# Two-block hybrid transformer with retention, convolutions, attention, MLP and expert-choice experts

A Trainium2 kernel in Tile, and a series of changes to it. Each change is traced through the code, then its result is given.

The kernel runs 1024 tokens of width 1024 through two blocks and keeps intermediate rows in DRAM tiles between phases. Weights stream in as raw units from `raw_ring`, are split by `split` into a high and a low F32R part in a `W` slot, and are consumed by three-pass matmuls that accumulate in PSUM banks `B0` to `B5`. In the expert phase, each of sixteen experts gathers 128 rows of `hf_d`, transposes them into `xT`, forms `hh` and its transposed `hres`, and, except for the last, adds the gated result `yy` into `x3_d` by an accumulating scatter; the last expert is added on chip through a one-hot matmul. Nearly every SBUF tile names its slot by a tag with `bufs=1`. Tile orders all engines and DMAs by the tracked accesses, and a tile gets its slot when the earlier holder's last reader has finished.

## The inputs

The reference program's inputs, by name, type and shape:

~~~text
x: float32 [1, 1024, 1024]
mem: float32 [1, 256, 1024]
positions: int32 [1, 1024]
norm_mix_w: float32 [1024]
w_in: float32 [1024, 2560]
conv_w: float32 [31, 512]
conv_b: float32 [512]
conv_ln_w: float32 [512]
conv_ln_b: float32 [512]
ret_gn_w: float32 [512]
w_out: float32 [1024, 1024]
norm_xattn_w: float32 [1024]
norm_mem_w: float32 [1024]
xq_w: float32 [1024, 1024]
xkv_w: float32 [1024, 2048]
xo_w: float32 [1024, 1024]
norm_mlp_w: float32 [1024]
mlp_up_w: float32 [1024, 4096]
mlp_down_w: float32 [4096, 1024]
norm_f_w: float32 [1024]
c_2: float32 [1, 1024]
ctx_2: float32 [1, 256, 1024]
c_ctx_2: float32 [1024]
w_ada_2: float32 [1, 1024, 6144]
b_ada_2: float32 [1, 6144]
g_mix_2: float32 [1, 1024]
w_in_2: float32 [1, 1024, 2304]
conv_w_2: float32 [1, 3, 512]
sink_2: float32 [1, 8]
w_out_2: float32 [1, 1024, 1024]
g_ffn_2: float32 [1, 1024]
w_router_2: float32 [1, 1024, 16]
w_gate_2: float32 [1, 16, 1024, 1024]
w_up_2: float32 [1, 16, 1024, 1024]
w_down_2: float32 [1, 16, 1024, 1024]
g_final_2: float32 [1024]
~~~

## The kernel

This version passes the check below. Parts that the changes do not touch are left out, as marked.

~~~python
import math
from contextlib import ExitStack
import numpy as np
import concourse.bass as bass
import concourse.tile as tile
from concourse import mybir
from concourse._compat import with_exitstack
F32 = mybir.dt.float32
F32R = mybir.dt.float32r
BF = mybir.dt.bfloat16
I32 = mybir.dt.int32
U32 = mybir.dt.uint32
AF = mybir.ActivationFunctionType
OP = mybir.AluOpType
AX = mybir.AxisListType
EPS = 1e-6
MLP_CHUNKS = [2, 2] + [4] * 7
D = 1024
S = 1024
HALF = 512
NEG = -1.0e30
INV_FREQ = [1.0, 0.5623413324356079, 0.3162277638912201, 0.17782793939113617,
# ... lines 23 to 27 left out
def tile_kernel(ctx: ExitStack, tc: tile.TileContext, d, out, stop=None, dbg=None):
    nc = tc.nc
    pe, act, dve, pool = nc.tensor, nc.scalar, nc.vector, nc.gpsimd
    cst = ctx.enter_context(tc.tile_pool(name="cst", bufs=1))
    sb = ctx.enter_context(tc.tile_pool(name="sb", bufs=1))
    psum = ExitStack()
    ps = [psum.enter_context(tc.tile_pool(name="psA", bufs=1, space=bass.MemoryType.PSUM))]
    def new_psum(name):
        psum.close()
        ps[0] = psum.enter_context(tc.tile_pool(name=name, bufs=1, space=bass.MemoryType.PSUM))
    ctx.callback(psum.close)
    dr = ctx.enter_context(tc.tile_pool(name="dr", bufs=1, space=bass.MemoryType.DRAM))
    cnt = [0]
    def nm(s):
        cnt[0] += 1
        return f"{s}_{cnt[0]}"
    def R(i, shape, dt=F32, name="r"):
        return sb.tile(shape, dt, tag=f"R{i}", bufs=1, name=nm(name))
    def T(i, shape, dt=F32, name="t"):
        return sb.tile(shape, dt, tag=f"T{i}", bufs=1, name=nm(name))
    def B(i, name="b"):
        return ps[0].tile([128, 512], F32, tag=f"B{i}", bufs=1, name=nm(name))
    class Ring:
        def __init__(self, items):
            self.items, self.n = list(items), 0
        def __call__(self):
            self.n += 1
            return self.items[(self.n - 1) % len(self.items)]
    tn = {}
    def tiny(shape, role=None, ring=32):
        n = tn.get(role, 0)
        tn[role] = n + 1
        return sb.tile(shape, F32, tag=f"y{role or ''}{n % ring}", bufs=1, name=nm("y"))
    ident = cst.tile([128, 128], F32, name="ident")
    with tc.high_priority(offset=4500):
        nc.sync.dma_start(ident, d["ident"])
    small = cst.tile([128, 216], F32, name="small")
    with tc.high_priority(offset=4000):
        nc.sync.dma_start(small, d["small"])
    kc = cst.tile([128, 40], F32, name="kc")
    nc.sync.dma_start(kc, d["kconst"])
    convw = small[:, 0:124].rearrange("p (c w) -> p c w", c=4)
    convb = small[:, 124:128]
    convw2 = small[:, 128:140].rearrange("p (c w) -> p c w", c=4)
    cvec = small[:, 140:156]
    g_in, g_x, g_mlp, g_mem, g_mix, g_ffn = (small[:, 156 + 8 * i:164 + 8 * i] for i in range(6))
# ... lines 74 to 79 left out
    def bcast(t, src, n):
        nc.sync.dma_start(t, bass.AP(tensor=src.tensor, offset=src.offset, ap=[[0, 128], [1, n]]))
        return t
    def bc(i, src, n=1024):
        return bcast(R(i, [128, n], name="bc"), src, n)
    def split(hi, lo, src):
        act.activation(hi, src, AF.Copy)
        dve.tensor_sub(lo, src, hi.bitcast(F32))
    raw_ring = [Ring([("raw", i) for i in range(3)])]
    w_ring = [Ring(range(5))]
    def raw_unit(src):
        pre, i = raw_ring[0]()
        raw = sb.tile([128, 1024], F32, tag=f"{pre}{i}", bufs=1, name=nm("raw"))
        nc.sync.dma_start(raw, src)
        return raw
    def wunits(src, i0, n, ahead=1500):
        res = []
        with tc.high_priority(offset=ahead):
            for u in range(i0, i0 + n):
                raw = raw_unit(src[u])
                w = sb.tile([128, 2, 1024], F32R, tag=f"W{w_ring[0]()}", bufs=1, name=nm("w"))
                split(w[:, 0, :], w[:, 1, :], raw)
                res.append(w)
        return res
    def mm3(out_, l, r, first, last):
        pe.matmul(out_, l[0], r[0], start=first, stop=False)
        pe.matmul(out_, l[0], r[1], start=False, stop=False)
        pe.matmul(out_, l[1], r[0], start=False, stop=last)
    def tm_part(p, lhs, units, k0, first, last):
        n = 2 * len(units)
        for k in range(n):
            w = units[k // 2]
            o = (k % 2) * 512
            mm3(p, lhs(k0 + k), (w[:, 0, o:o + 512], w[:, 1, o:o + 512]), first and k == 0, last and k == n - 1)
    def tm_block(p, lhs, units):
        tm_part(p, lhs, units, 0, True, True)
    def fm_block(p, unit, rhs, n=512):
        for k in range(8):
            mm3(p[:, :n], (unit[:, 0, k * 128:(k + 1) * 128], unit[:, 1, k * 128:(k + 1) * 128]),
                rhs(k), k == 0, k == 7)
    def rsqrt_of(ss, scale, n=1, eps=EPS):
        v = tiny([128, n])
        dve.tensor_scalar(v, ss, scale, eps, op0=OP.mult, op1=OP.add)
        s = tiny([128, n])
        act.activation(s, v, AF.Sqrt)
        r = tiny([128, n])
        dve.reciprocal(r, s)
        a = tiny([128, n])
        dve.tensor_mul(a, r, r)
        dve.tensor_mul(a, a, v)
        dve.tensor_scalar(a, a, -0.5, 1.5, op0=OP.mult, op1=OP.add)
        r2 = tiny([128, n])
        dve.tensor_mul(r2, r, a)
        return r2
    junk = cst.tile([128, 1024], BF, name="junk")
    def sumsq(x):
        ss = tiny([128, 1])
        act.activation(junk, x, AF.Square, accum_out=ss)
        return ss
    def row_rstd(x):
        return rsqrt_of(sumsq(x), 1.0 / D)
    def unit_rows(x):
        dve.tensor_scalar(x, x, row_rstd(x), None, op0=OP.mult)
        return x
    def scaled(dst, x, r, gain):
        dve.scalar_tensor_tensor(dst, x, r, gain, op0=OP.mult, op1=OP.mult)
        return dst
    tmod = Ring([4, 5, 7])
    def evac_split(hi, lo, p, gain=None, shift=None):
        if gain is None:
            act.activation(hi, p, AF.Copy)
            dve.tensor_sub(lo, p, hi.bitcast(F32))
        elif shift is None:
            act.activation(hi, p, AF.Copy, scale=gain)
            dve.scalar_tensor_tensor(lo, p, gain, hi.bitcast(F32), op0=OP.mult, op1=OP.subtract)
        else:
            n = p.shape[-1]
            f = T(tmod(), [128, n], name="mod")
            act.activation(f, p, AF.Identity, scale=gain, bias=shift)
            dve.tensor_copy(hi, f)
            dve.tensor_sub(lo, f, hi.bitcast(F32))
    def col(c, k):
        return None if c is None else c[:, k:k + 1]
    def to_fm(xs, regs, banks, name="hT", gain=None, shift=None):
        res = []
        for k, reg in enumerate(regs):
            p = B(banks(), "ptT")
            for j, x in enumerate(xs):
                pe.transpose(p[:, j * 128:(j + 1) * 128], x[:, k * 128:(k + 1) * 128], ident)
            h = R(reg, [128, 2, 512], F32R, name=name)
            evac_split(h[:, 0, :], h[:, 1, :], p, col(gain, k), col(shift, k))
            res.append(h)
        return res
    def fm_pairs(xs, regs, banks, gain, shift=None):
        res = []
        for kp in range(4):
# ... lines 176 to 187 left out
        return res
    def pair_rhs(hP, sl):
        def f(k):
            h = hP[k // 2]
            return (h[:, k % 2, 0, sl], h[:, k % 2, 1, sl])
        return f
    def fm_one(x, regs, banks, parts=(0, 1), res=None, gain=None, shift=None):
        res = {} if res is None else res
        for kp in parts:
            p = B(banks(), "pt1")
            for kk in range(4):
                k = 4 * kp + kk
                pe.transpose(p[:, kk * 128:(kk + 1) * 128], x[:, k * 128:(k + 1) * 128], ident)
            h = R(regs[kp], [128, 2, 512], F32R, name="x1T")
            if gain is None:
                evac_split(h[:, 0, :], h[:, 1, :], p)
            else:
                f = T(tmod(), [128, 512], name="mod")
                for kk in range(4):
                    k, cs_ = 4 * kp + kk, rows(kk)
                    act.activation(f[:, cs_], p[:, cs_], AF.Identity, scale=col(gain, k), bias=col(shift, k))
                dve.tensor_copy(h[:, 0, :], f)
                dve.tensor_sub(h[:, 1, :], f, h[:, 0, :].bitcast(F32))
            res[kp] = h
        def f(k):
            h = res[k // 4]
            o = (k % 4) * 128
            return (h[:, 0, o:o + 128], h[:, 1, o:o + 128])
        return f, res
    def tile_of(hT, t):
        half, j = divmod(t, 4)
        def f(k):
            h = hT[half][k]
            return (h[:, 0, j * 128:(j + 1) * 128], h[:, 1, j * 128:(j + 1) * 128])
        return f
    def half_of(hT, half):
        def f(k):
            h = hT[half][k]
            return (h[:, 0, :], h[:, 1, :])
        return f
    def rows(t, n=1):
        return slice(t * 128, (t + n) * 128)
    def dbg_store(name, ap, src):
        if dbg is not None and name in dbg:
            nc.gpsimd.dma_start(dbg[name][ap], src)
    def load(t, src):
        nc.sync.dma_start(t, src)
        return t
    def store(dst, t):
        nc.sync.dma_start(dst, t)
    def dram(shape, name, dt=F32):
        return dr.tile(shape, dt, name=name)
    H = {0: list(range(0, 8)), 1: list(range(8, 16))}
# ... lines 241 to 251 left out
    pos_i = cst.tile([128, 8], I32, name="pos_i")
    load(pos_i, d["positions"])
    posf = cst.tile([128, 8], F32, name="posf")
# ... lines 255 to 259 left out
    TWO_PI = 2 * math.pi
# ... lines 261 to 263 left out
    MAGIC = 12582912.0
    def turns(k, a, unit):
        dve.tensor_scalar(k, a, 1.0 / (TWO_PI * unit), MAGIC, op0=OP.mult, op1=OP.add)
        dve.tensor_scalar(k, k, MAGIC, unit, op0=OP.subtract, op1=OP.mult)
    def less(a, k, c):
        dve.scalar_tensor_tensor(a, k, -c, a, op0=OP.mult, op1=OP.add)
# ... lines 270 to 316 left out
    for t in range(8):
# ... lines 318 to 322 left out
        A = T(4 + 2 * (t % 2), [128, 512], name="rotA")
# ... lines 324 to 328 left out
        A = A.rearrange("p (g h f) -> p g h f", g=16, h=2)
# ... lines 330 to 336 left out
    def v_tile(t):
        p = B(pv_ring(), "v")
        tm_block(p, tile_of(hT, t), uv)
        r2 = T(tr2(), [128, 512], name="vt")
        act.activation(r2, p, AF.Copy)
        store(v_d[t], r2)
    M = load(R(21, [128, 8, 128], name="M"), d["decay"].rearrange("p (h i) -> p h i", h=8))
# ... lines 344 to 347 left out
    def retention(t):
# ... lines 349 to 352 left out
        qr = load(R(4 + t % 2, [128, 2, 512], name="qr"), qr_d[t])
        qkt, rg = qr[:, 0, :], qr[:, 1, :]
        vt = load(T(t % 2, [128, 512], name="vl"), v_d[t])
        p = B(2, "qkT")
        for b in range(4):
            pe.transpose(p[:, b * 128:(b + 1) * 128], qkt[:, b * 128:(b + 1) * 128], ident)
        qkT = qkTs[0][:, t % 2, :]
        act.activation(qkT, p, AF.Copy)
        for hh in range(4):
            hs = slice(32 * hh, 32 * hh + 32)
            act.activation(qbd[hs, :, hh, :], p[hs, 0:256].rearrange("p (b i) -> p b i", b=2), AF.Copy)
        PT = []
        for b in range(2):
            p = B(3 + b, "sc")
            pe.matmul(p, qkT[:, (2 + b) * 128:(3 + b) * 128], qbd[:, b].rearrange("p h i -> p (h i)"), start=True, stop=True)
            pf = T(2 + b, [128, 512], name="pf")
# ... lines 369 to 371 left out
        for b in range(2):
            p = B(3 + b, "yin")
            for q in range(2):
                ps_ = slice(q * 256, (q + 1) * 256)
                pe.matmul(p[:, ps_], vt[:, rows(2 * b + q)], PT[b][:, ps_], start=True, stop=True)
            pv = p.rearrange("p (q h i) -> p q h i", q=2, h=2)
            for r in range(2):
                act.activation(yF[64 * r:64 * r + 64, 2 * b:2 * b + 2, :], pv[64 * r:64 * r + 64, :, r, :], AF.Copy)
        p = B(2, "yT")
        for q in range(4):
            pe.transpose(p[:, q * 128:(q + 1) * 128], yF[:, q, :], ident)
        yt = T(5, [128, 8, 64], name="yt")
        p3 = p.rearrange("p (h e) -> p h e", h=8)
        if t > 0:
# ... lines 386 to 390 left out
            dve.tensor_mul(yx, px.rearrange("p (h e) -> p h e", h=8), xi[:, :, None].to_broadcast([128, 8, 64]))
            dve.tensor_add(yt, p3, yx)
        else:
            dve.tensor_copy(yt, p3)
        if t < 7:
            kz = T(6, [128, 8, 32], name="kz")
# ... lines 397 to 400 left out
            for b in range(2):
                vs = slice(b * 256, (b + 1) * 256)
                pe.matmul(p[:, vs], kzf[:, rows(b)], vt[:, vs], start=True, stop=True)
            p4 = p.rearrange("p (b h e) -> p b h e", b=2, h=4)
            for hh in range(4):
                hs = slice(32 * hh, 32 * hh + 32)
                act.activation(kvm[hs, :, hh, :], p4[hs, :, hh, :], AF.Copy)
            if t == 0:
                dve.tensor_copy(St, kvm.rearrange("p b h e -> p (b h e)"))
            else:
                for b in range(2):
                    vs = slice(b * 256, (b + 1) * 256)
                    dve.scalar_tensor_tensor(St[:, vs], St[:, vs], g128[:, b:b + 1], kvm[:, b].rearrange("p h e -> p (h e)"),
                                             op0=OP.mult, op1=OP.add)
        st = tiny([128, 8, 6], "bst", 1)
        mv = tiny([128, 8, 2], "bmv", 2)
        for h in range(8):
            dve.bn_stats(st[:, h, :], yt[:, h, :])
        for h in range(8):
            dve.bn_aggr(mv[:, h, :], st[:, h, :])
        r = rsqrt_of(mv[:, :, 1], 1.0, n=8)
        for h in range(8):
            dve.tensor_scalar(yt[:, h, :], yt[:, h, :], mv[:, h, 0:1], r[:, h:h + 1], op0=OP.subtract, op1=OP.mult)
        ytf = yt.rearrange("p h e -> p (h e)")
        dve.tensor_mul(ytf, rg, ytf)
        store(yr_d[t], ytf)
    for t in range(8):
        v_tile(t)
    ug = wunits(d["w_in_tm"], 0, 4)
    def rg_tile(t):
        p = B(pv_ring(), "rg")
        tm_block(p, tile_of(hT, t), ug)
        r2 = T(tr2(), [128, 512], name="rg")
        act.activation(r2, p, AF.Silu)
        store(qr_d[t][:, 1, :], r2)
    for t in range(4):
        rg_tile(t)
    for t in range(4):
        retention(t)
        rg_tile(4 + t)
    for t in range(4, 8):
        retention(t)
    H = {0: [0, 1, 2, 3, 8, 9, 10, 11], 1: [4, 5, 6, 7, 12, 13, 14, 15]}
    ptl = Ring([6, 7])
    zr = Ring([0, 1, 2, 3])
    def merged_ret(half):
        yr = [R(17 + 2 * half + i, [128, 2, 512], name="yr") for i in range(2)]
        for j in range(4):
            load(yr[j // 2][:, j % 2, :], yr_d[half * 4 + j])
        return to_fm([yr[j // 2][:, j % 2, :] for j in range(4)], H[half][:4], ptl, name="mT", gain=g_ret)
    def merged_conv(half):
# ... lines 452 to 456 left out
        for j in range(4):
            p = B(ptl(), "yc")
            for c in range(4):
                pe.transpose(p[:, c * 128:(c + 1) * 128], yh[c // 2][:, c % 2, rows(j)], ident)
            st = tiny([128, 6])
            mv = tiny([128, 2])
            dve.bn_stats(st, p)
            dve.bn_aggr(mv, st)
            r = rsqrt_of(mv[:, 1:2], 1.0)
            z = R(zr(), [128, 512], name="z")
            dve.tensor_scalar(z, p, mv[:, 0:1], r, op0=OP.subtract, op1=OP.mult)
            zs.append(z)
        con = []
# ... lines 470 to 483 left out
    for h in range(4):
# ... lines 485 to 488 left out
        kt = R(24 + h, [128, 2, 512], F32R, name="Kt")
        evac_split(kt[:, 0, :], kt[:, 1, :], p)
        Kt.append(kt)
    for nb in range(2):
# ... lines 493 to 502 left out
    def add_out(src, units_src, act_T, tiles, dst_d, name, hxr):
        for nb in range(2):
            uni = wunits(units_src, 4 * nb, 4)
            cs = slice(nb * 512, (nb + 1) * 512)
            for t in tiles:
                x = load(hxr(), src[rows(t), cs])
                p = B(pm(), "wo")
                tm_block(p, tile_of(act_T, t), uni)
                dve.tensor_add(x, p, x)
                store(dst_d[rows(t), cs], x)
                dbg_store(name, (rows(t), cs), x)
    def hx_place():
        return T(hxT(), [128, 512], name="hx")
    def normed(src, half, g, regs, hregs, name):
        xs = []
        for j in range(4):
            x = load(R(regs[j], [128, 1024], name="hin"), src[rows(half * 4 + j), :])
            xs.append(unit_rows(x))
        return to_fm(xs, hregs, pt, name=name, gain=g)
    h1_d = dram([1024, 1024], "h1_d")
    h2_d = dram([1024, 1024], "h2_d")
    HIN = [17, 18, 19, 20]
# ... lines 525 to 529 left out
    def xattn(half):
        oT = []
        for h in range(4):
# ... lines 533 to 541 left out
            for jp in range(2):
# ... lines 543 to 554 left out
                P = T(Pring(), [128, 2, 256], name="P")
# ... lines 556 to 564 left out
            PT = []
# ... lines 566 to 593 left out
    ones = cst.tile([128, 1], F32, name="ones")
    dve.memset(ones, 1.0)
    cs = cst.tile([128, 16], F32, name="cs")
# ... lines 597 to 620 left out
    UT = {0: [16, 21, 22, 23], 1: [17, 18, 19, 20]}
    ch0 = 0
    for ch, fbs in enumerate(MLP_CHUNKS):
# ... lines 624 to 651 left out
        if 1 <= ch < 7:
            mod_group(2 * ch - 2)
            mod_group(2 * ch - 1)
    def row_bc(i, r):
        return bc(i, mod_d[r:r + 1, :])
    def gain_of(i, src, r, tmp):
        a = row_bc(i, r)
        g = bc(tmp, src)
        dve.scalar_tensor_tensor(a, a, 1.0, g, op0=OP.add, op1=OP.mult)
        return a
    wf = bc(32, d["norm_f_w"])
    modc = cst.tile([128, 4, 8], F32, name="modc")
    for i, r in enumerate((1, 0, 7, 6)):
        load(modc[:, i, :], mod_d[r:r + 1, :].rearrange("o (k p) -> p (o k)", k=8))
    for i in (0, 2):
        dve.scalar_tensor_tensor(modc[:, i, :], modc[:, i, :], 1.0, g_mix, op0=OP.add, op1=OP.mult)
    a1, sh1, ca1, csh = (modc[:, i, :] for i in range(4))
    x2_d = dram([1024, 1024], "x2_d")
    hT2 = {}
    Z = [4, 5, 6, 7, 16, 17, 18, 19]
    zs = []
    for t in range(8):
# ... lines 674 to 677 left out
        s2 = sumsq(x)
        r = rsqrt_of(s1, 1.0 / D)
        q2 = tiny([128, 1])
        dve.tensor_mul(q2, r, r)
        dve.tensor_mul(q2, q2, s2)
        r2 = rsqrt_of(q2, 1.0 / D)
        r3 = tiny([128, 1])
        dve.tensor_mul(r3, r, r2)
        z = R(Z[t], [128, 1024], name="z")
        dve.tensor_scalar(z, x, r3, None, op0=OP.mult)
        act.activation(x, x, AF.Copy, scale=r)
        store(x2_d[rows(t), :], x)
        zs.append(z)
# ... lines 691 to 693 left out
    def rotate(dst, p, nh, t):
        pv = p.rearrange("p (g f) -> p g f", f=32)
        A = T(2, [128, nh * 64], name="rA")
        Bt = T(3, [128, nh * 64], name="rB")
        dve.tensor_mul(A.rearrange("p (g f) -> p g f", f=32), pv,
                       rope[:, 0, t, None, :].to_broadcast([128, 2 * nh, 32]))
        dve.tensor_mul(Bt.rearrange("p (g f) -> p g f", f=32), pv,
                       rope[:, 1, t, None, :].to_broadcast([128, 2 * nh, 32]))
        A = A.rearrange("p (h x f) -> p h x f", h=nh, x=2)
# ... lines 703 to 707 left out
    def kv_tile(lhs, uni, t, kdst, vdst):
# ... lines 709 to 717 left out
            rotate(kr, p[:, 0:128], 2, t)
        else:
            act.activation(kr, p[:, 0:128], AF.Copy)
        kd = wk.rearrange("p (h l i e) -> p h l i e", h=2, l=2, i=2)
        kr3 = kr.rearrange("p (h e) -> p h e", h=2)
        for i in range(2):
            act.activation(kd[:, :, 0, i, :], kr3, AF.Copy)
            dve.tensor_sub(kd[:, :, 1, i, :], kr3, kd[:, :, 0, 0, :].bitcast(F32))
        pp = B(pt(), "kT")
        for i in range(4):
            pe.transpose(pp[:, rows(i)], wk[:, rows(i)].bitcast(F32), ident)
        for i in range(4):
            act.activation(kdst[i], pp[:, rows(i)], AF.Copy)
        v2 = vdst.rearrange("p (h l e) -> p h l e", h=2, l=2)
        pv = p[:, 128:256].rearrange("p (h e) -> p h e", h=2)
        evac_split(v2[:, :, 0, :], v2[:, :, 1, :], pv)
    K2 = [R(24 + i, [128, 1024], F32R, name="K2") for i in range(4)]
    K2c = R(22, [128, 4, 256], F32R, name="K2c")
    V2 = [R(i, [128, 4, 256], F32R, name="V2") for i in (23, 20, 21)]
    q_d = [dram([128, 512], f"q_{t}") for t in range(8)]
    def kv_latent(t, uni):
        kv_tile(tile_of(hT2, t), uni, t, [K2[i][:, rows(t)] for i in range(4)], V2[1 + t // 4][:, t % 4, :])
    def q_tile(t, uni):
        p = B(pm(), "q2")
        tm_block(p, tile_of(hT2, t), uni)
        qr = T(t % 2, [128, 512], name="qr")
        rotate(qr, p, 8, t)
        store(q_d[t], qr)
    ukv = wunits(d["w_in2_kv"], 0, 2)
    for t in range(4):
        kv_latent(t, ukv)
    for t in range(2):
        hcT = fm_one(cx[t], [14, 15], pt, gain=ca1, shift=csh)[0]
        kv_tile(hcT, ukv, None, [K2c[:, i, rows(t)] for i in range(4)], V2[0][:, t, :])
    hT2[1] = to_fm(zs[4:], H[1], pt, name="hT2", gain=a1, shift=sh1)
# ... lines 753 to 758 left out
    sink8 = cst.tile([128, 8], F32, name="sink8")
    bcast(sink8, d["sink"], 8)
    nsink = cst.tile([128, 8], F32, name="nsink")
    dve.tensor_scalar(nsink, sink8, -1.0, None, op0=OP.mult)
    wmr = T(7, [128, 512], F32R, name="wmr")
    wm = load(T(8, [128, 512], name="wm"), d["wmask"])
    act.activation(wmr, wm, AF.Copy)
    identr = wmr[:, 384:512]
    at_d = [dram([512, 512], f"at_{h}") for h in range(2)]
    new_psum("psB")
    PO = Ring([5])
    PTB = Ring([6, 7])
    pT = Ring([(0, 1), (2, 3)])
    w_ring[0] = Ring(range(4))
    PW = sb.tile([128, 3, 640], F32, tag="W4", bufs=1, name="PW")
    def p_place(kv, i):
        if kv == 0:
            return R(28 + i, [128, 640], name="P2")
        return R(18, [128, 640], name="P2") if i == 3 else PW[:, i, :]
    def attention(t):
        qt = load(T(6, [128, 512], name="qt"), q_d[t])
        qT = R([19, 32][t % 2], [128, 4, 2, 128], F32R, name="qT2")
        p = B(PTB(), "q2T")
        for i in range(4):
            pe.transpose(p[:, rows(i)], qt[:, rows(i)], ident)
        p4 = p.rearrange("p (h i) -> p h i", h=4)
        for r in range(2):
            src = p4[64 * r:64 * r + 64, :, :]
            act.activation(qT[0:64, :, r, :], src, AF.Copy)
            dve.tensor_sub(qT[64:128, :, r, :], src, qT[0:64, :, r, :].bitcast(F32))
        qT = qT.rearrange("p h r i -> p (h r) i")
        lo, hi = max(t - 1, 0), min(t + 1, 7)
        nl = (hi - lo + 1) * 128
        m0 = 0 if t > 0 else 128
        for kv in range(2):
            Pl = []
            for hp in range(2):
                sm = tiny([128, 4, 2])
                nmx = tiny([128, 2])
                h0 = 4 * kv + 2 * hp
                for jj in range(2):
                    h = h0 + jj
                    s2 = ps[0].tile([128, 1024], F32, tag=f"D{jj}", bufs=1, name=nm("s2"))
                    pc, pl, sc = s2[:, 256:512], s2[:, 512:512 + nl], s2[:, 256:512 + nl]
                    pe.matmul(pl, identr, wmr[:, m0:m0 + nl], start=True, stop=False)
                    for l in range(2):
                        pe.matmul(pl, qT[:, h, :], K2[2 * kv + l][:, lo * 128:lo * 128 + nl],
                                  start=False, stop=(l == 1))
                    for l in range(2):
                        pe.matmul(pc, qT[:, h, :], K2c[:, 2 * kv + l, :], start=(l == 0), stop=(l == 1))
                    mx = tiny([128, 1])
                    dve.tensor_reduce(mx, sc, axis=AX.X, op=OP.max)
                    dve.scalar_tensor_tensor(nmx[:, jj:jj + 1], mx, -0.125, nsink[:, h:h + 1], op0=OP.mult, op1=OP.min)
                    P = p_place(kv, 2 * hp + jj)
                    act.activation(P[:, :256 + nl], sc, AF.Exp, bias=nmx[:, jj:jj + 1], scale=0.125,
                                   accum_out=sm[:, 0, jj:jj + 1])
                    Pl.append(P)
                dve.tensor_add(sm[:, 2, :], sink8[:, h0:h0 + 2], nmx)
                act.activation(sm[:, 1, :], sm[:, 2, :], AF.Exp)
                rs = tiny([128, 2])
                dve.tensor_add(rs, sm[:, 0, :], sm[:, 1, :])
                dve.reciprocal(rs, rs)
                for jj in range(2):
                    P = Pl[2 * hp + jj]
                    dve.tensor_scalar(P[:, :256 + nl], P[:, :256 + nl], rs[:, jj:jj + 1], None, op0=OP.mult)
            nkb = 2 + (hi - lo + 1)
            po = B(PO(), "o2")
            for kb in range(nkb):
                p = B(PTB(), "P2T")
                for i in range(4):
                    pe.transpose(p[:, rows(i)], Pl[i][:, rows(kb)], ident)
                i0, i1 = pT()
                ph, pl_ = T(i0, [128, 512], F32R, name="P2h"), T(i1, [128, 512], F32R, name="P2l")
                evac_split(ph, pl_, p)
                vt = kb if kb < 2 else 4 + lo + kb - 2
                vv = V2[vt // 4][:, vt % 4, kv * 128:(kv + 1) * 128]
# ... lines 835 to 840 left out
            cor = T(4, [128, 512], name="cor")
            act.activation(cor[64:128, :], po[64:128, :], AF.Copy)
            att = T(5, [128, 512], name="att")
            dve.tensor_add(att[0:64, :], po[0:64, :], cor[64:128, :])
            ao = at_d[t // 4][kv * 256:(kv + 1) * 256, rows(t % 4)].rearrange("(h e) i -> e h i", h=4)
            store(ao, att[0:64, :].rearrange("p (h i) -> p h i", h=4))
    for t in range(8):
        attention(t)
    c_d = {}
    pmc = Ring([0])
    for c in range(4):
        uni = wunits(d["w_in2_fm"], 3 * c, 3)
        uc = R(16, [128, 1024], name="u2")
        yc = R(17, [128, 1024], name="y2")
        for half in range(2):
            sl = slice(half * HALF, (half + 1) * HALF)
            g = T(8, [128, 512], name="cg")
            p = B(pmc(), "cg")
            fm_block(p, uni[0], half_of(hT2, half))
            act.activation(g, p, AF.Copy)
            p = B(pmc(), "hv")
            fm_block(p, uni[1], half_of(hT2, half))
            dve.tensor_mul(uc[:, sl], p, g)
        dve.tensor_scalar(yc, uc, convw2[:, c, 1:2], None, op0=OP.mult)
        dve.scalar_tensor_tensor(yc[:, 1:], uc[:, :1023], convw2[:, c, 0:1], yc[:, 1:], op0=OP.mult, op1=OP.add)
        dve.scalar_tensor_tensor(yc[:, :1023], uc[:, 1:], convw2[:, c, 2:3], yc[:, :1023], op0=OP.mult, op1=OP.add)
        c_d[c] = dram([128, 1024], f"c_{c}")
        for half in range(2):
            sl = slice(half * HALF, (half + 1) * HALF)
            p = B(pmc(), "bg")
            fm_block(p, uni[2], half_of(hT2, half))
            dve.tensor_mul(yc[:, sl], p, yc[:, sl])
            store(c_d[c][:, sl], yc[:, sl])
    w_ring[0] = Ring(range(5))
    new_psum("psC")
    gt1 = row_bc(16, 2)
    a2 = gain_of(17, d["g_ffn"], 4, 32)
    sh2 = row_bc(32, 3)
    x3_d = dram([1024, 1024], "x3_d")
    hf_d = dram([1024, 1024], "hf_d")
    wr = T(8, [128, 8, 16], name="wr")
    aff = T(7, [128, 4, 48], name="aff")
    dve.memset(aff, 0.0)
    load(wr, d["w_router"].rearrange("p (k e) -> p k e", k=8))
    modc2 = cst.tile([128, 2, 8], F32, name="modc2")
    for i, r in enumerate((4, 3)):
        load(modc2[:, i, :], mod_d[r:r + 1, :].rearrange("o (k p) -> p (o k)", k=8))
    dve.scalar_tensor_tensor(modc2[:, 0, :], modc2[:, 0, :], 1.0, g_ffn, op0=OP.add, op1=OP.mult)
    p = B(7, "lb")
    for k in range(8):
        pe.matmul(p[:, :16], modc2[:, 1, k:k + 1].to_broadcast([128, 128]), wr[:, k, :], start=(k == 0), stop=(k == 7))
    lbias = cst.tile([128, 16], F32, name="lbias")
    act.activation(lbias, p[:, :16], AF.Copy)
    dve.tensor_mul(wr, wr, modc2[:, 0, :, None].to_broadcast([128, 8, 16]))
    pw = Ring([0, 1, 2, 3])
# ... lines 896 to 899 left out
    def mixed(half):
# ... lines 901 to 913 left out
        for nb in range(2):
            uni = wunits(d["w_out2_tm"], 4 * nb, 4)
            for j in range(4):
# ... lines 917 to 919 left out
                tm_block(p, tile_of(m2, t), uni)
                sl = slice(nb * 512, (nb + 1) * 512)
                g = T(gtr(), [128, 512], name="gated")
                dve.tensor_mul(g, p, gt1[:, sl])
                dve.tensor_add(x[:, sl], g, x[:, sl])
                if nb == 0:
                    continue
                fT = R(fTr(), [128, 8, 128], name="x3T")
                for b in range(2):
                    p = B(pr_(), "x3T")
                    for i in range(4):
                        pe.transpose(p[:, rows(i)], x[:, rows(4 * b + i)], ident)
                    act.activation(fT[:, 4 * b:4 * b + 4, :].rearrange("p k i -> p (k i)"), p, AF.Copy)
                pl = B(pr_(), "lg")
                for k in range(8):
                    pe.matmul(pl[:, :16], fT[:, k, :], wr[:, k, :], start=(k == 0), stop=(k == 7))
                r = row_rstd(x)
                dve.scalar_tensor_tensor(af[:, j, :], pl[:, :16], r, lbias, op0=OP.mult, op1=OP.add)
                store(x3_d[rows(t), :], x)
                dbg_store("x3", (rows(t), slice(0, 1024)), x)
                scaled(x, x, r, a2)
                dve.tensor_add(x, x, sh2)
                store(hf_d[rows(t), :], x)
        mx = tiny([128, 4])
        dve.tensor_reduce(mx, af, axis=AX.X, op=OP.max)
        dve.tensor_sub(af, af, mx[:, :, None].to_broadcast([128, 4, 16]))
        act.activation(af, af, AF.Exp)
        sm = tiny([128, 4])
        dve.tensor_reduce(sm, af, axis=AX.X, op=OP.add)
        dve.reciprocal(sm, sm)
        dve.tensor_mul(af, af, sm[:, :, None].to_broadcast([128, 4, 16]))
# ... lines 951 to 956 left out
    for j in range(4):
        pe.transpose(p[:48, rows(j)], aff[:, j, :], ident)
    act.activation(aT, p[:48, :], AF.Copy)
    top = T(5, [48, 3, 128], name="top")
    G, Iu, If = top[:, 0, :], top[:, 1, :].bitcast(U32), top[:, 2, :]
    for r in range(16):
        sl = slice(8 * r, 8 * r + 8)
        dve.max(G[:, sl], aT)
        dve.max_index(Iu[:, sl], G[:, sl], aT)
        if r < 15:
            dve.match_replace(out=aT, in_to_replace=G[:, sl], in_values=aT, imm_value=-1.0)
    dve.tensor_scalar(If, Iu, kc[:48, 38:39], None, op0=OP.add)
    p = B(4, "GT")
    pe.transpose(p[:, 0:48], G, ident[:48, :48])
# ... lines 971 to 973 left out
    A = gi[:, :, 0, :]
    p = B(5, "rev")
    pe.matmul(p[:, :96], anti, gi.rearrange("p a h e -> p (a h e)"), start=True, stop=True)
    bd = T(1, [128, 2, 3, 16], name="bd")
    dve.tensor_copy(bd.rearrange("p a h e -> p (a h e)"), p[:, :96])
    bv = bd[:, :, 2, :]
    GT = cst.tile([128, 16], F32, name="GT")
    IT = cst.tile([128, 16], U32, name="IT")
    pick = T(2, [128, 2, 16], name="pick")
    dve.tensor_sub(pick[:, 1, :], A[:, 1, :], bv[:, 1, :])
    dve.tensor_tensor(pick[:, 0, :], A[:, 0, :], bv[:, 0, :], op=OP.is_ge)
    dve.tensor_mul(pick[:, 1, :], pick[:, 1, :], pick[:, 0, :])
    dve.tensor_add(IT, pick[:, 1, :], bv[:, 1, :])
    dve.tensor_max(GT, A[:, 0, :], bv[:, 0, :])
    it_last = cst.tile([128, 1], F32, name="it_last")
    dve.tensor_add(it_last, pick[:, 1, 15:16], bv[:, 1, 15:16])
    raw_ring[0] = Ring([("R", i) for i in list(range(8, 16)) + list(range(0, 8))] + [("raw", i) for i in range(3)])
    PTB = Ring([6, 7])
    gt2 = row_bc(30, 5)
    pga = Ring([0, 1, 2, 3])
    sar = Ring([0, 1])
    xT = {}
    def gather(e):
        xs = R(16 + e % 2, [128, 1024], name="xs")
        nc.gpsimd.indirect_dma_start(out=xs, out_offset=None, in_=hf_d,
                                     in_offset=bass.IndirectOffsetOnAxis(ap=IT[:, e:e + 1], axis=0))
        b = 18 + 2 * (e % 2)
        xT[e] = fm_one(xs, [b, b + 1], PTB)[0]
    gather(0)
    for e in range(16):
        hh = R(22 + e % 2, [128, 1024], name="hh")
        hreg = [24 + 2 * (e % 2), 25 + 2 * (e % 2)]
        hT_, hres = None, {}
        for nb in range(2):
            sl = slice(nb * 512, (nb + 1) * 512)
            ua = wunits(d["experts"], e * 24 + nb * 8, 4, 1500 if e + nb else 1)
            p = B(pga(), "ga")
            tm_block(p, xT[e], ua)
            sa = T(sar(), [128, 512], name="sa")
            act.activation(sa, p, AF.Silu)
            uu = wunits(d["experts"], e * 24 + nb * 8 + 4, 4)
            p = B(pga(), "up")
            tm_block(p, xT[e], uu)
            dve.tensor_mul(hh[:, sl], p, sa)
            hT_, hres = fm_one(hh, hreg, PTB, parts=(nb,), res=hres)
        if e < 15:
            gather(e + 1)
        yy = R(28 + e % 2, [128, 1024], name="yy")
        pd = [B(4 + nb, "dn") for nb in range(2)]
        for kp in range(2):
            for nb in range(2):
                ud = wunits(d["experts"], e * 24 + 16 + kp * 4 + nb * 2, 2)
                tm_part(pd[nb], hT_, ud, 4 * kp, kp == 0, kp == 1)
        for nb in range(2):
            sl = slice(nb * 512, (nb + 1) * 512)
            dve.scalar_tensor_tensor(yy[:, sl], pd[nb], GT[:, e:e + 1], gt2[:, sl], op0=OP.mult, op1=OP.mult)
        if e < 15:
            nc.gpsimd.indirect_dma_start(out=x3_d, out_offset=bass.IndirectOffsetOnAxis(ap=IT[:, e:e + 1], axis=0),
                                         in_=yy, in_offset=None, compute_op=OP.add)
    gf = bc(16, d["g_final"])
    iota = bc(18, d["iota"])
    hot = R(31, [128, 1024], F32R, name="hot")
    dve.tensor_scalar(hot, iota, it_last, None, op0=OP.is_equal)
    yr = sb.tile([128, 2, 1024], F32R, tag=f"W{w_ring[0]()}", bufs=1, name=nm("yr"))
    for nb in range(2):
        sl = slice(nb * 512, (nb + 1) * 512)
        split(yr[:, 0, sl], yr[:, 1, sl], yy[:, sl])
    pf_ = Ring([6, 7, 0, 1, 2, 3])
    xs = [raw_unit(x3_d[rows(t), :]) for t in range(8)]
    for t in range(8):
        x = xs[t]
        for nb in range(2):
            sl = slice(nb * 512, (nb + 1) * 512)
            p = B(pf_(), "fin")
            for l in range(2):
                pe.matmul(p, hot[:, rows(t)], yr[:, l, sl], start=(l == 0), stop=(l == 1))
            dve.tensor_add(x[:, sl], p, x[:, sl])
        scaled(x, x, row_rstd(x), gf)
        store(out[rows(t), :], x)
def _tm(W, cols):
    K = W.shape[0]
    res = []
    for c0 in cols:
        b = W[:, c0:c0 + 512].reshape(K // 256, 2, 128, 512)
        res.append(np.transpose(b, (0, 2, 1, 3)).reshape(K // 256, 128, 1024))
    return np.ascontiguousarray(np.concatenate(res, 0))
def _fm(W, cols):
    res = []
    for c0 in cols:
        b = W[:, c0:c0 + 128].reshape(-1, 8, 128, 128)
        res.append(np.transpose(b, (0, 2, 1, 3)).reshape(-1, 128, 1024))
    return np.ascontiguousarray(np.concatenate(res, 0))
def _colp(v):
    return np.ascontiguousarray(v.reshape(-1, 128).T)
def _constants():
# ... lines 1069 to 1071 left out
    kc = np.zeros((128, 40), np.float32)
    sc = 32.0 ** -0.5
    kc[:, 0:8] = np.exp(lg[None, :] * (127 - p)[:, None])
    kc[:, 8:16] = np.exp(lg[None, :] * (p + 1)[:, None]) * sc
    for b in range(2):
        kc[:, 16 + b] = np.exp(lg[4 * b + p // 32] * 128)
    for hh in range(4):
        kc[:, 18 + hh] = (p // 32 == hh)
    kc[:, 38] = 512.0 * (p >= 32)
    kc[:, 22:38] = np.array(INV_FREQ, np.float32)[None, :]
# ... lines 1082 to 1084 left out
    M = np.zeros((128, 8, 128), np.float64)
    for hh in range(8):
        M[:, hh, :] = np.where(same, np.exp(lg[hh] * np.abs(i - j)), np.where(j < i, np.exp(lg[hh] * np.maximum(i - j, 0)), 0.0)) * sc
    row = np.repeat(np.arange(16), 64).astype(np.float32)
    col = np.tile(np.arange(64), 16).astype(np.float32)
# ... lines 1090 to 1096 left out
    wm[:, 384:512] = np.eye(128)
    return {"ident": np.eye(128, dtype=np.float32), "iota": np.arange(1024, dtype=np.float32), "anti": np.ascontiguousarray(np.eye(128, dtype=np.float32)[::-1]), "kconst": kc, "rope": rope, "wmask": wm,
            "decay": M.reshape(128, 1024).astype(np.float32)}
def layout(inputs):
# ... lines 1101 to 1124 left out
    W = f["w_in"]
# ... lines 1126 to 1141 left out
    W = f["w_in_2"][0]
# ... lines 1143 to 1157 left out
def build(shapes, stop=None, dbg=None):
    import concourse.bacc as bacc
    nc = bacc.Bacc("TRN2", target_bir_lowering=False, num_devices=1)
    d = {n: nc.dram_tensor(n, s, dt, kind="ExternalInput").ap() for n, (s, dt) in shapes.items()}
    out = nc.dram_tensor("out_0_dram", (S, D), F32, kind="ExternalOutput").ap()
    dd = {n: nc.dram_tensor(n, s, F32, kind="ExternalOutput").ap() for n, s in (dbg or {}).items()}
    with tile.TileContext(nc) as tc:
        tile_kernel(tc, d, out, stop=stop, dbg=dd)
    return nc
def kernel(**inputs):
    from concourse.bass_utils import run_bass_kernel_spmd as _run
    arrays = layout(inputs)
    nc = build({n: (v.shape, mybir.dt.from_np(v.dtype)) for n, v in arrays.items()})
    r = _run(nc, [arrays], core_ids=[0])
    return r.results[0]["out_0_dram"].reshape(1, S, D)
~~~

## The check

Each version is built for the chip and then run in the instruction-level simulator with its race detector on. The run must end, and the outputs must be finite and agree with the reference within bounds. A version can fail by a data race (a PSUM bank conflict among them), a semaphore race, a deadlock, NaN or inf, wrong values, a read of memory that it has not written, or a refusal by the build. The simulator fills memory that was never written with NaN and refuses most reads of bytes that still belong to an earlier tile. Tile gives a tile its slot at its first write; tiles of one tag take their slots in the order in which the code first writes them, while other ready work may be reordered; a deadlock over slots is found when the kernel is built.

## Change 1, to the kernel above

~~~diff
--- before.py
+++ after.py
@@ -1018,7 +1018,7 @@
             hT_, hres = fm_one(hh, hreg, PTB, parts=(nb,), res=hres)
         if e < 15:
             gather(e + 1)
-        yy = R(28 + e % 2, [128, 1024], name="yy")
+        yy = R(17, [128, 1024], name="yy")
         pd = [B(4 + nb, "dn") for nb in range(2)]
         for kp in range(2):
             for nb in range(2):
~~~

The change places every expert's `yy` in `R17` instead of alternating it between `R28` and `R29`. Two things are to be checked: whether each `yy` and the odd-numbered `xs` tiles of `gather`, which also use `R17`, are first written in an order that lets each be released before the next needs the slot, and whether the last `yy` remains intact in `R17` until `split` has read it.

`gather(e + 1)` stands before `yy = R(17, [128, 1024], name="yy")` in trip `e`. First writes to `R17` therefore run xs 1, yy 0, yy 1, xs 3, yy 2, yy 3, and so on to xs 15, yy 14, yy 15. An odd `xs` is read only by its eight `pe.transpose` calls in `fm_one`, which need banks `B6` and `B7` and no `yy`. A `yy` below expert 15 is read only by the scatter that ends its own trip. So yy 0 waits for transposes of xs 1, yy 1 for scatter 0, and xs 3 for scatter 1, each earlier in the code. Every wait on the single slot points backwards, and no circle closes.

Expert 15 has no scatter, so yy 15 is read by `split(yr[:, 0, sl], yr[:, 1, sl], yy[:, sl])`. The `R`, `W` and raw tiles taken after it are `gf` in `R16`, `iota` in `R18`, `hot` in `R31`, `yr` in a `W` slot, and eight raw units from a ring of `R0` to `R15` and `raw0` to `raw2`. None names `R17`, so both halves stay intact until they are split.

Verdict: it passes the check.

Result: the version passed the check.

## Change 2, on top of change 1

~~~diff
--- before.py
+++ after.py
@@ -413,16 +413,17 @@
                     dve.scalar_tensor_tensor(St[:, vs], St[:, vs], g128[:, b:b + 1], kvm[:, b].rearrange("p h e -> p (h e)"),
                                              op0=OP.mult, op1=OP.add)
         st = tiny([128, 8, 6], "bst", 1)
-        mv = tiny([128, 8, 2], "bmv", 2)
-        for h in range(8):
-            dve.bn_stats(st[:, h, :], yt[:, h, :])
-        for h in range(8):
-            dve.bn_aggr(mv[:, h, :], st[:, h, :])
-        r = rsqrt_of(mv[:, :, 1], 1.0, n=8)
-        for h in range(8):
-            dve.tensor_scalar(yt[:, h, :], yt[:, h, :], mv[:, h, 0:1], r[:, h:h + 1], op0=OP.subtract, op1=OP.mult)
-        ytf = yt.rearrange("p h e -> p (h e)")
-        dve.tensor_mul(ytf, rg, ytf)
+        with tc.high_priority(offset=200):
+            mv = tiny([128, 8, 2], "bmv", 2)
+            for h in range(8):
+                dve.bn_stats(st[:, h, :], yt[:, h, :])
+            for h in range(8):
+                dve.bn_aggr(mv[:, h, :], st[:, h, :])
+            r = rsqrt_of(mv[:, :, 1], 1.0, n=8)
+            for h in range(8):
+                dve.tensor_scalar(yt[:, h, :], yt[:, h, :], mv[:, h, 0:1], r[:, h:h + 1], op0=OP.subtract, op1=OP.mult)
+            ytf = yt.rearrange("p h e -> p (h e)")
+            dve.tensor_mul(ytf, rg, ytf)
         store(yr_d[t], ytf)
     for t in range(8):
         v_tile(t)
@@ -730,7 +731,8 @@
             act.activation(kdst[i], pp[:, rows(i)], AF.Copy)
         v2 = vdst.rearrange("p (h l e) -> p h l e", h=2, l=2)
         pv = p[:, 128:256].rearrange("p (h e) -> p h e", h=2)
-        evac_split(v2[:, :, 0, :], v2[:, :, 1, :], pv)
+        with tc.high_priority(offset=100):
+            evac_split(v2[:, :, 0, :], v2[:, :, 1, :], pv)
     K2 = [R(24 + i, [128, 1024], F32R, name="K2") for i in range(4)]
     K2c = R(22, [128, 4, 256], F32R, name="K2c")
     V2 = [R(i, [128, 4, 256], F32R, name="V2") for i in (23, 20, 21)]
@@ -807,8 +809,9 @@
                     for l in range(2):
                         pe.matmul(pc, qT[:, h, :], K2c[:, 2 * kv + l, :], start=(l == 0), stop=(l == 1))
                     mx = tiny([128, 1])
-                    dve.tensor_reduce(mx, sc, axis=AX.X, op=OP.max)
-                    dve.scalar_tensor_tensor(nmx[:, jj:jj + 1], mx, -0.125, nsink[:, h:h + 1], op0=OP.mult, op1=OP.min)
+                    with tc.high_priority(offset=1000):
+                        dve.tensor_reduce(mx, sc, axis=AX.X, op=OP.max)
+                        dve.scalar_tensor_tensor(nmx[:, jj:jj + 1], mx, -0.125, nsink[:, h:h + 1], op0=OP.mult, op1=OP.min)
                     P = p_place(kv, 2 * hp + jj)
                     act.activation(P[:, :256 + nl], sc, AF.Exp, bias=nmx[:, jj:jj + 1], scale=0.125,
                                    accum_out=sm[:, 0, jj:jj + 1])
@@ -857,19 +860,23 @@
             g = T(8, [128, 512], name="cg")
             p = B(pmc(), "cg")
             fm_block(p, uni[0], half_of(hT2, half))
-            act.activation(g, p, AF.Copy)
+            with tc.high_priority(offset=2000):
+                act.activation(g, p, AF.Copy)
             p = B(pmc(), "hv")
             fm_block(p, uni[1], half_of(hT2, half))
-            dve.tensor_mul(uc[:, sl], p, g)
-        dve.tensor_scalar(yc, uc, convw2[:, c, 1:2], None, op0=OP.mult)
-        dve.scalar_tensor_tensor(yc[:, 1:], uc[:, :1023], convw2[:, c, 0:1], yc[:, 1:], op0=OP.mult, op1=OP.add)
-        dve.scalar_tensor_tensor(yc[:, :1023], uc[:, 1:], convw2[:, c, 2:3], yc[:, :1023], op0=OP.mult, op1=OP.add)
+            with tc.high_priority(offset=2000):
+                dve.tensor_mul(uc[:, sl], p, g)
+        with tc.high_priority(offset=2000):
+            dve.tensor_scalar(yc, uc, convw2[:, c, 1:2], None, op0=OP.mult)
+            dve.scalar_tensor_tensor(yc[:, 1:], uc[:, :1023], convw2[:, c, 0:1], yc[:, 1:], op0=OP.mult, op1=OP.add)
+            dve.scalar_tensor_tensor(yc[:, :1023], uc[:, 1:], convw2[:, c, 2:3], yc[:, :1023], op0=OP.mult, op1=OP.add)
         c_d[c] = dram([128, 1024], f"c_{c}")
         for half in range(2):
             sl = slice(half * HALF, (half + 1) * HALF)
             p = B(pmc(), "bg")
             fm_block(p, uni[2], half_of(hT2, half))
-            dve.tensor_mul(yc[:, sl], p, yc[:, sl])
+            with tc.high_priority(offset=2000):
+                dve.tensor_mul(yc[:, sl], p, yc[:, sl])
             store(c_d[c][:, sl], yc[:, sl])
     w_ring[0] = Ring(range(5))
     new_psum("psC")
@@ -987,9 +994,10 @@
     dve.tensor_max(GT, A[:, 0, :], bv[:, 0, :])
     it_last = cst.tile([128, 1], F32, name="it_last")
     dve.tensor_add(it_last, pick[:, 1, 15:16], bv[:, 1, 15:16])
-    raw_ring[0] = Ring([("R", i) for i in list(range(8, 16)) + list(range(0, 8))] + [("raw", i) for i in range(3)])
+    raw_ring[0] = Ring([("R", i) for i in H[0] + [24, 25, 26, 27, 18, 19, 20, 21]]
+                       + [("raw", i) for i in range(3)] + [("R", i) for i in H[1] + [32]])
     PTB = Ring([6, 7])
-    gt2 = row_bc(30, 5)
+    gt2 = row_bc(16, 5)
     pga = Ring([0, 1, 2, 3])
     sar = Ring([0, 1])
     xT = {}
@@ -1030,8 +1038,8 @@
         if e < 15:
             nc.gpsimd.indirect_dma_start(out=x3_d, out_offset=bass.IndirectOffsetOnAxis(ap=IT[:, e:e + 1], axis=0),
                                          in_=yy, in_offset=None, compute_op=OP.add)
-    gf = bc(16, d["g_final"])
-    iota = bc(18, d["iota"])
+    gf = bc(28, d["g_final"])
+    iota = bc(29, d["iota"])
     hot = R(31, [128, 1024], F32R, name="hot")
     dve.tensor_scalar(hot, iota, it_last, None, op0=OP.is_equal)
     yr = sb.tile([128, 2, 1024], F32R, tag=f"W{w_ring[0]()}", bufs=1, name=nm("yr"))
~~~

The change raises the priority of several vector and scalar steps, reorders `raw_ring` over other `R` tags, and moves `gt2` to `R16` and `gf` and `iota` to `R28` and `R29`. Two things are to be checked: whether `gt2` keeps `R16` through its last read alongside the `xs` tiles of `gather`, and whether raw units on `R18`–`R21` and `R24`–`R27` can alternate with `xT` and `hres`.

`gt2 = row_bc(16, 5)` is written before `gather(0)` and is read by two `dve.scalar_tensor_tensor` calls in each of sixteen trips, so it holds `R16` until trip 15. `xs = R(16 + e % 2, [128, 1024], name="xs")` makes expert 0's `xs` the next tile of `R16`, with one slot. Its gather waits for `gt2`. The first read of `gt2` needs `pd`, which needs `hT_`, `hh` and `tm_block(p, xT[e], ua)`, and `xT[0]` is transposed from that same `xs`. The circle is closed.

Behind it, four `ua` units and the first `uu` unit fill all five `W` slots. The second `uu` unit needs the first `ua` unit's slot, which no matmul frees, so the raw units in `R9`, `R10` and `R11` are never split and the ring stalls.

At the second place, the ring's thirteenth unit sits in `R18`: it is the first `uu` unit of expert 0's second half. `R18` holds `xT[0]`, which that unit's own matmuls must read, so this is a second circle. It comes later, because `xT[0]` is not written until `xs` has `R16`.

Verdict: it deadlocks.

Result: the version deadlocked.

~~~text
DeadlockException: Deadlock detected!
Tile raw_2996_16330 (needed by I-16331, InstDMACopy from kernel.py::93) is waiting for a slot of tag 'R9' of pool 'sb' (bufs=1); all of that tag's slots are held by raw_2918_15957.
Tile raw_2998_16335 (needed by I-16336, InstDMACopy from kernel.py::93) is waiting for a slot of tag 'R10' of pool 'sb' (bufs=1); all of that tag's slots are held by raw_2920_15962.
Tile raw_3000_16340 (needed by I-16341, InstDMACopy from kernel.py::93) is waiting for a slot of tag 'R11' of pool 'sb' (bufs=1); all of that tag's slots are held by raw_2922_15967.
Tile raw_3035_16515 (needed by I-16516, InstDMACopy from kernel.py::93) is waiting for a slot of tag 'raw2' of pool 'sb' (bufs=1); all of that tag's slots are held by raw_2960_16152.
[cut]
~~~

## Change 3, on top of change 1

~~~diff
--- before.py
+++ after.py
@@ -413,16 +413,17 @@
                     dve.scalar_tensor_tensor(St[:, vs], St[:, vs], g128[:, b:b + 1], kvm[:, b].rearrange("p h e -> p (h e)"),
                                              op0=OP.mult, op1=OP.add)
         st = tiny([128, 8, 6], "bst", 1)
-        mv = tiny([128, 8, 2], "bmv", 2)
-        for h in range(8):
-            dve.bn_stats(st[:, h, :], yt[:, h, :])
-        for h in range(8):
-            dve.bn_aggr(mv[:, h, :], st[:, h, :])
-        r = rsqrt_of(mv[:, :, 1], 1.0, n=8)
-        for h in range(8):
-            dve.tensor_scalar(yt[:, h, :], yt[:, h, :], mv[:, h, 0:1], r[:, h:h + 1], op0=OP.subtract, op1=OP.mult)
-        ytf = yt.rearrange("p h e -> p (h e)")
-        dve.tensor_mul(ytf, rg, ytf)
+        with tc.high_priority(offset=200):
+            mv = tiny([128, 8, 2], "bmv", 2)
+            for h in range(8):
+                dve.bn_stats(st[:, h, :], yt[:, h, :])
+            for h in range(8):
+                dve.bn_aggr(mv[:, h, :], st[:, h, :])
+            r = rsqrt_of(mv[:, :, 1], 1.0, n=8)
+            for h in range(8):
+                dve.tensor_scalar(yt[:, h, :], yt[:, h, :], mv[:, h, 0:1], r[:, h:h + 1], op0=OP.subtract, op1=OP.mult)
+            ytf = yt.rearrange("p h e -> p (h e)")
+            dve.tensor_mul(ytf, rg, ytf)
         store(yr_d[t], ytf)
     for t in range(8):
         v_tile(t)
@@ -730,7 +731,8 @@
             act.activation(kdst[i], pp[:, rows(i)], AF.Copy)
         v2 = vdst.rearrange("p (h l e) -> p h l e", h=2, l=2)
         pv = p[:, 128:256].rearrange("p (h e) -> p h e", h=2)
-        evac_split(v2[:, :, 0, :], v2[:, :, 1, :], pv)
+        with tc.high_priority(offset=100):
+            evac_split(v2[:, :, 0, :], v2[:, :, 1, :], pv)
     K2 = [R(24 + i, [128, 1024], F32R, name="K2") for i in range(4)]
     K2c = R(22, [128, 4, 256], F32R, name="K2c")
     V2 = [R(i, [128, 4, 256], F32R, name="V2") for i in (23, 20, 21)]
@@ -807,8 +809,9 @@
                     for l in range(2):
                         pe.matmul(pc, qT[:, h, :], K2c[:, 2 * kv + l, :], start=(l == 0), stop=(l == 1))
                     mx = tiny([128, 1])
-                    dve.tensor_reduce(mx, sc, axis=AX.X, op=OP.max)
-                    dve.scalar_tensor_tensor(nmx[:, jj:jj + 1], mx, -0.125, nsink[:, h:h + 1], op0=OP.mult, op1=OP.min)
+                    with tc.high_priority(offset=1000):
+                        dve.tensor_reduce(mx, sc, axis=AX.X, op=OP.max)
+                        dve.scalar_tensor_tensor(nmx[:, jj:jj + 1], mx, -0.125, nsink[:, h:h + 1], op0=OP.mult, op1=OP.min)
                     P = p_place(kv, 2 * hp + jj)
                     act.activation(P[:, :256 + nl], sc, AF.Exp, bias=nmx[:, jj:jj + 1], scale=0.125,
                                    accum_out=sm[:, 0, jj:jj + 1])
@@ -857,19 +860,23 @@
             g = T(8, [128, 512], name="cg")
             p = B(pmc(), "cg")
             fm_block(p, uni[0], half_of(hT2, half))
-            act.activation(g, p, AF.Copy)
+            with tc.high_priority(offset=2000):
+                act.activation(g, p, AF.Copy)
             p = B(pmc(), "hv")
             fm_block(p, uni[1], half_of(hT2, half))
-            dve.tensor_mul(uc[:, sl], p, g)
-        dve.tensor_scalar(yc, uc, convw2[:, c, 1:2], None, op0=OP.mult)
-        dve.scalar_tensor_tensor(yc[:, 1:], uc[:, :1023], convw2[:, c, 0:1], yc[:, 1:], op0=OP.mult, op1=OP.add)
-        dve.scalar_tensor_tensor(yc[:, :1023], uc[:, 1:], convw2[:, c, 2:3], yc[:, :1023], op0=OP.mult, op1=OP.add)
+            with tc.high_priority(offset=2000):
+                dve.tensor_mul(uc[:, sl], p, g)
+        with tc.high_priority(offset=2000):
+            dve.tensor_scalar(yc, uc, convw2[:, c, 1:2], None, op0=OP.mult)
+            dve.scalar_tensor_tensor(yc[:, 1:], uc[:, :1023], convw2[:, c, 0:1], yc[:, 1:], op0=OP.mult, op1=OP.add)
+            dve.scalar_tensor_tensor(yc[:, :1023], uc[:, 1:], convw2[:, c, 2:3], yc[:, :1023], op0=OP.mult, op1=OP.add)
         c_d[c] = dram([128, 1024], f"c_{c}")
         for half in range(2):
             sl = slice(half * HALF, (half + 1) * HALF)
             p = B(pmc(), "bg")
             fm_block(p, uni[2], half_of(hT2, half))
-            dve.tensor_mul(yc[:, sl], p, yc[:, sl])
+            with tc.high_priority(offset=2000):
+                dve.tensor_mul(yc[:, sl], p, yc[:, sl])
             store(c_d[c][:, sl], yc[:, sl])
     w_ring[0] = Ring(range(5))
     new_psum("psC")
@@ -994,15 +1001,14 @@
     sar = Ring([0, 1])
     xT = {}
     def gather(e):
-        xs = R(16 + e % 2, [128, 1024], name="xs")
+        xs = R(28, [128, 1024], name="xs")
         nc.gpsimd.indirect_dma_start(out=xs, out_offset=None, in_=hf_d,
                                      in_offset=bass.IndirectOffsetOnAxis(ap=IT[:, e:e + 1], axis=0))
-        b = 18 + 2 * (e % 2)
-        xT[e] = fm_one(xs, [b, b + 1], PTB)[0]
+        xT[e] = fm_one(xs, [29, 30], PTB)[0]
     gather(0)
     for e in range(16):
-        hh = R(22 + e % 2, [128, 1024], name="hh")
-        hreg = [24 + 2 * (e % 2), 25 + 2 * (e % 2)]
+        hh = R(31, [128, 1024], name="hh")
+        hreg = [22, 23]
         hT_, hres = None, {}
         for nb in range(2):
             sl = slice(nb * 512, (nb + 1) * 512)
@@ -1030,8 +1036,8 @@
         if e < 15:
             nc.gpsimd.indirect_dma_start(out=x3_d, out_offset=bass.IndirectOffsetOnAxis(ap=IT[:, e:e + 1], axis=0),
                                          in_=yy, in_offset=None, compute_op=OP.add)
-    gf = bc(16, d["g_final"])
-    iota = bc(18, d["iota"])
+    gf = bc(28, d["g_final"])
+    iota = bc(29, d["iota"])
     hot = R(31, [128, 1024], F32R, name="hot")
     dve.tensor_scalar(hot, iota, it_last, None, op0=OP.is_equal)
     yr = sb.tile([128, 2, 1024], F32R, tag=f"W{w_ring[0]()}", bufs=1, name=nm("yr"))
~~~

The change raises the priority of several vector and scalar steps and gives `xs`, `xT`, `hh` and `hreg` one fixed set of `R` tags for all experts. Two things are to be checked: whether each expert's `xs`, `xT`, `hh` and `hres` can be released before the next expert's first writes need their slots, and whether `gt2` keeps `R30` until its last read alongside the `xT` tiles.

For expert `e`, `xs` in `R28` and `hh` in `R31` are read by eight transposes each, `xT` by four `tm_block` calls, and `hres` in `R22` and `R23` by four `tm_part` calls. Each of these readers stands in the code before expert `e + 1` first writes the same tag, and none needs a tile of that next expert. The rotation by itself holds.

`gt2 = row_bc(30, 5)` is still written before `gather(0)` and read in all sixteen trips. `xT[e] = fm_one(xs, [29, 30], PTB)[0]` places the second half of `xT[0]` in `R30` too, and its `evac_split` must wait for `gt2`.

In `tm_part`, `ua` units one and two serve `k` 0 to 3 from `R29`; units three and four serve `k` 4 to 7 from `R30` and keep their `W` slots. The fourth `uu` unit needs the third `ua` unit's slot and stays raw in `R15`; the next half's first unit needs the fourth `ua` unit's. The gate sum never finishes, so `hh`, `pd` and the first read of `gt2` never come, and `R30` is never released.

Verdict: it deadlocks.

Result: the version deadlocked.

~~~text
DeadlockException: Deadlock detected!
Tile raw_2979_16239 (needed by I-16240, InstDMACopy from kernel.py::93) is waiting for a slot of tag 'R0' of pool 'sb' (bufs=1); all of that tag's slots are held by raw_2927_16006.
Tile raw_2987_16281 (needed by I-16282, InstDMACopy from kernel.py::93) is waiting for a slot of tag 'R3' of pool 'sb' (bufs=1); all of that tag's slots are held by raw_2933_16021.
Tile raw_3000_16340 (needed by I-16341, InstDMACopy from kernel.py::93) is waiting for a slot of tag 'raw0' of pool 'sb' (bufs=1); all of that tag's slots are held by raw_2956_16130.
Tile raw_3004_16372 (needed by I-16373, InstDMACopy from kernel.py::93) is waiting for a slot of tag 'raw1' of pool 'sb' (bufs=1); all of that tag's slots are held by raw_2958_16135.
[cut]
~~~

## Change 4, on top of change 1

~~~diff
--- before.py
+++ after.py
@@ -857,19 +857,23 @@
             g = T(8, [128, 512], name="cg")
             p = B(pmc(), "cg")
             fm_block(p, uni[0], half_of(hT2, half))
-            act.activation(g, p, AF.Copy)
+            with tc.high_priority(offset=2000):
+                act.activation(g, p, AF.Copy)
             p = B(pmc(), "hv")
             fm_block(p, uni[1], half_of(hT2, half))
-            dve.tensor_mul(uc[:, sl], p, g)
-        dve.tensor_scalar(yc, uc, convw2[:, c, 1:2], None, op0=OP.mult)
-        dve.scalar_tensor_tensor(yc[:, 1:], uc[:, :1023], convw2[:, c, 0:1], yc[:, 1:], op0=OP.mult, op1=OP.add)
-        dve.scalar_tensor_tensor(yc[:, :1023], uc[:, 1:], convw2[:, c, 2:3], yc[:, :1023], op0=OP.mult, op1=OP.add)
+            with tc.high_priority(offset=2000):
+                dve.tensor_mul(uc[:, sl], p, g)
+        with tc.high_priority(offset=2000):
+            dve.tensor_scalar(yc, uc, convw2[:, c, 1:2], None, op0=OP.mult)
+            dve.scalar_tensor_tensor(yc[:, 1:], uc[:, :1023], convw2[:, c, 0:1], yc[:, 1:], op0=OP.mult, op1=OP.add)
+            dve.scalar_tensor_tensor(yc[:, :1023], uc[:, 1:], convw2[:, c, 2:3], yc[:, :1023], op0=OP.mult, op1=OP.add)
         c_d[c] = dram([128, 1024], f"c_{c}")
         for half in range(2):
             sl = slice(half * HALF, (half + 1) * HALF)
             p = B(pmc(), "bg")
             fm_block(p, uni[2], half_of(hT2, half))
-            dve.tensor_mul(yc[:, sl], p, yc[:, sl])
+            with tc.high_priority(offset=2000):
+                dve.tensor_mul(yc[:, sl], p, yc[:, sl])
             store(c_d[c][:, sl], yc[:, sl])
     w_ring[0] = Ring(range(5))
     new_psum("psC")
@@ -987,22 +991,22 @@
     dve.tensor_max(GT, A[:, 0, :], bv[:, 0, :])
     it_last = cst.tile([128, 1], F32, name="it_last")
     dve.tensor_add(it_last, pick[:, 1, 15:16], bv[:, 1, 15:16])
-    raw_ring[0] = Ring([("R", i) for i in list(range(8, 16)) + list(range(0, 8))] + [("raw", i) for i in range(3)])
+    raw_ring[0] = Ring([("R", i) for i in H[0] + [24, 25, 26, 27, 18, 19, 20, 21]]
+                       + [("raw", i) for i in range(3)] + [("R", i) for i in H[1] + [32]])
     PTB = Ring([6, 7])
-    gt2 = row_bc(30, 5)
+    gt2 = row_bc(16, 5)
     pga = Ring([0, 1, 2, 3])
     sar = Ring([0, 1])
     xT = {}
     def gather(e):
-        xs = R(16 + e % 2, [128, 1024], name="xs")
+        xs = R(28, [128, 1024], name="xs")
         nc.gpsimd.indirect_dma_start(out=xs, out_offset=None, in_=hf_d,
                                      in_offset=bass.IndirectOffsetOnAxis(ap=IT[:, e:e + 1], axis=0))
-        b = 18 + 2 * (e % 2)
-        xT[e] = fm_one(xs, [b, b + 1], PTB)[0]
+        xT[e] = fm_one(xs, [29, 30], PTB)[0]
     gather(0)
     for e in range(16):
-        hh = R(22 + e % 2, [128, 1024], name="hh")
-        hreg = [24 + 2 * (e % 2), 25 + 2 * (e % 2)]
+        hh = R(31, [128, 1024], name="hh")
+        hreg = [22, 23]
         hT_, hres = None, {}
         for nb in range(2):
             sl = slice(nb * 512, (nb + 1) * 512)
@@ -1030,8 +1034,8 @@
         if e < 15:
             nc.gpsimd.indirect_dma_start(out=x3_d, out_offset=bass.IndirectOffsetOnAxis(ap=IT[:, e:e + 1], axis=0),
                                          in_=yy, in_offset=None, compute_op=OP.add)
-    gf = bc(16, d["g_final"])
-    iota = bc(18, d["iota"])
+    gf = bc(28, d["g_final"])
+    iota = bc(29, d["iota"])
     hot = R(31, [128, 1024], F32R, name="hot")
     dve.tensor_scalar(hot, iota, it_last, None, op0=OP.is_equal)
     yr = sb.tile([128, 2, 1024], F32R, tag=f"W{w_ring[0]()}", bufs=1, name=nm("yr"))
~~~

The change raises the priority of the second convolution's elementwise steps, reorders `raw_ring`, moves `gt2`, `gf` and `iota`, and gives `xs`, `xT`, `hh` and `hreg` fixed tags. Two things are to be checked: whether every `R` tag in `raw_ring` is free of tiles that the expert loop still reads, and whether single slots for `xs`, `xT`, `hh` and `hres` can be released in the order the next expert needs.

`H` is the later dictionary here, so the ring has `R0` to `R15`, `R18` to `R21`, `R24` to `R27`, `R32` and `raw0` to `raw2`: 28 places. The expert loop keeps `gt2` in `R16`, `yy` in `R17`, `hres` in `R22` and `R23`, `xs` in `R28`, `xT` in `R29` and `R30`, and `hh` in `R31`. The two sets share no tag. The first 28 raw units take places left by earlier phases; each later one waits for the split of the unit 28 before it, and that split for the `W` slot of a unit five before. After 384 units the eight final loads take eight distinct places, `R5` to `R7`, `R12` to `R15` and `R32`, clear of `gf`, `iota` and `hot`.

Expert `e`'s `xs` ends at eight transposes, `xT` at four `tm_block` calls that stand before `gather(e + 1)`, `hh` at its eight transposes, and `hres` at the four `tm_part` calls. All stand before the next expert's first write of the same tag and need no tile of expert `e + 1`. `yy` ends at its own scatter, or for expert 15 at `split`. Every wait points backwards, so each single slot is passed on.

Verdict: it passes the check.

Result: the version passed the check.

## Change 5, on top of change 4

~~~diff
--- before.py
+++ after.py
@@ -50,7 +50,10 @@
     class Ring:
         def __init__(self, items):
             self.items, self.n = list(items), 0
+            self.first = []
         def __call__(self):
+            if self.first:
+                return self.first.pop(0)
             self.n += 1
             return self.items[(self.n - 1) % len(self.items)]
     tn = {}
@@ -991,8 +994,10 @@
     dve.tensor_max(GT, A[:, 0, :], bv[:, 0, :])
     it_last = cst.tile([128, 1], F32, name="it_last")
     dve.tensor_add(it_last, pick[:, 1, 15:16], bv[:, 1, 15:16])
-    raw_ring[0] = Ring([("R", i) for i in H[0] + [24, 25, 26, 27, 18, 19, 20, 21]]
-                       + [("raw", i) for i in range(3)] + [("R", i) for i in H[1] + [32]])
+    places = [("R", i) for i in H[0] + [24, 25, 26, 27, 18, 19, 20, 21]] + [("raw", i) for i in range(3)] + [("R", i) for i in H[1] + [32]]
+    raw_ring[0] = Ring(places)
+    raw_ring[0].first = places[:5] + [("R", i) for i in (22, 23, 17, 31)]
+    raw_ring[0].n = 5
     PTB = Ring([6, 7])
     gt2 = row_bc(16, 5)
     pga = Ring([0, 1, 2, 3])
~~~

The change adds a `first` list to `Ring` and places raw units six to nine of the expert phase in `R22`, `R23`, `R17` and `R31` before the ring resumes. Two things are to be checked: whether the raw units in `R22`, `R23` and `R17` are released before `hres` and `yy` need those slots, and whether the raw unit in `R31` and expert 0's `hh` can hold it without waiting on each other.

Expert 0's first half takes eight raw units: `ua` in `R0` to `R3`, then `uu` in `R8`, `R22`, `R23` and `R17`. The last three are freed by their splits, which feed the first `up` block. `hres` part 0 in `R22` is transposed from the `hh` half which that block produces, part 1 in `R23` comes later, and `yy` in `R17` follows the down matmuls. Those three slots pass on in order.

The ninth unit, in `R31`, is the first `ua` unit of the second half. In the code it follows `dve.tensor_mul(hh[:, sl], p, sa)` of the first half, which is the first write of `hh = R(31, [128, 1024], name="hh")`. So `hh` holds the one slot and the unit waits. `hh` is released after the transposes of its second half; that half needs `sa`, which needs the gate matmuls of the second half, whose first unit is this one. The circle is closed.

The next four units fill four `W` slots. The fourteenth, raw in `R25`, shares the ninth unit's `W` tag and must follow it, so `R25` stays held.

Verdict: it deadlocks.

Result: the version deadlocked.

~~~text
DeadlockException: Deadlock detected!
Tile raw_3031_16493 (needed by I-16494, InstDMACopy from kernel.py::96) is waiting for a slot of tag 'R18' of pool 'sb' (bufs=1); all of that tag's slots are held by raw_2956_16130.
Tile raw_3035_16515 (needed by I-16516, InstDMACopy from kernel.py::96) is waiting for a slot of tag 'R20' of pool 'sb' (bufs=1); all of that tag's slots are held by raw_2960_16152.
Tile raw_3037_16520 (needed by I-16521, InstDMACopy from kernel.py::96) is waiting for a slot of tag 'R21' of pool 'sb' (bufs=1); all of that tag's slots are held by raw_2962_16157.
Tile raw_3025_16454 (needed by I-16455, InstDMACopy from kernel.py::96) is waiting for a slot of tag 'R25' of pool 'sb' (bufs=1); all of that tag's slots are held by raw_2939_16058.
[cut]
~~~
